# A change to a kernel

A Trainium2 kernel in Tile for eight cores. Each change is traced through the code before it is run; then its result is given, and at the end why.

## The inputs

From the reference program:

~~~python
D_MODEL = 4096
BATCH = 1
SEQ = 256
DEPTH = 1
MIX_WIDTH = 2 * D_MODEL
D_SSM = MIX_WIDTH // 2
SSM_HEADDIM = 64
SSM_HEADS = D_SSM // SSM_HEADDIM
SSM_GROUPS = 8
SSM_HEADS_PER_GROUP = SSM_HEADS // SSM_GROUPS
SSM_STATE = 128
SSM_CHUNK = 128
D_XBC = D_SSM + 2 * SSM_GROUPS * SSM_STATE
D_LRU = MIX_WIDTH - D_SSM
LRU_BLOCK = 256
LRU_HEADS = D_LRU // LRU_BLOCK
LRU_C = 8.0
CONV_WIDTH = 4
NORM_EPS = 1e-5
DEEPNORM_ALPHA = (2.0 * DEPTH) ** 0.25
DEEPNORM_BETA = (8.0 * DEPTH) ** -0.25
SPLIT_SIZES = (D_SSM, D_XBC, SSM_HEADS, D_LRU, D_LRU)
SPLIT_POINTS = tuple(int(v) for v in np.cumsum(SPLIT_SIZES)[:-1])
D_IN_PROJ = sum(SPLIT_SIZES)
kernel_name = "hymba_style_ssd_rglru_deepnorm"
_first_inputs = setup_float32
_narrow_inputs = setup_float32
~~~

The reference program's inputs, by name, type and shape, before any split over the cores:

~~~text
x: bfloat16 [1, 256, 4096]
w_in: bfloat16 [1, 4096, 18496]
ssd_conv_w: bfloat16 [1, 4, 6144]
ssd_conv_b: bfloat16 [1, 6144]
ssd_dt_bias: bfloat16 [1, 64]
ssd_a_log: bfloat16 [1, 64]
ssd_d: bfloat16 [1, 64]
ssd_norm_w: bfloat16 [1, 4096]
lru_conv_w: bfloat16 [1, 4, 4096]
lru_conv_b: bfloat16 [1, 4096]
lru_wa: bfloat16 [1, 16, 256, 256]
lru_ba: bfloat16 [1, 16, 256]
lru_wx: bfloat16 [1, 16, 256, 256]
lru_bx: bfloat16 [1, 16, 256]
lru_lambda: bfloat16 [1, 4096]
w_out: bfloat16 [1, 8192, 4096]
ln_g: bfloat16 [1, 4096]
ln_b: bfloat16 [1, 4096]
~~~

## The kernel

This version passes the check below. Parts that the changes do not touch are left out, as marked.

~~~python
import ml_dtypes
import numpy as np
import concourse.bass as bass
import concourse.tile as tile
from concourse import mybir
from concourse.libnrt import PhysicalAddress, get_dma_mask_from_physical, logical_to_physical_core_id
A = mybir.ActivationFunctionType
OP = mybir.AluOpType
BF = mybir.dt.bfloat16
F32 = mybir.dt.float32
ALL = ("core_a", "core_b", "hbm")
ALPHA = 2.0 ** 0.25
EPS = 1e-5
S = 256
KT = 32
GROUPS = [list(range(8))]
def input_shard_spec():
    return {
        "w_out": (None, None, ALL),
        "ssd_dt_bias": (None, ALL),
        "ssd_a_log": (None, ALL),
        "ssd_d": (None, ALL),
# ... lines 23 to 32 left out
    }
def _consts(nc):
    bf = ml_dtypes.bfloat16
    s = np.arange(128)[:, None]
# ... lines 37 to 53 left out
def kernel(tc: tile.TileContext, ins: dict, outs: list) -> None:
# ... lines 55 to 67 left out
    ):
        ident = cp.tile([128, 128], BF, name="ident")
        pid = nc.sync.partition_id()
        bc_off = pid * 128 + (pid % 2) * 896 + 4096
        def bank(name, tag, shape=(128, 512), dt_=F32):
            return po.tile(list(shape), dt_, name=name, tag=tag)
        xT = cp.tile([128, 16, S], BF, name="xT")
        xG = cp.tile([128, 16, S], BF, name="xG")
        ev_s = cp.tile([128, 8, 1024], BF, name="evs")
        ev_l = cp.tile([128, 8, 1024], BF, name="evl")
        stg = [cp.tile([128, 8, 2], F32, name=f"stg{h}") for h in range(2)]
        og = [cp.tile([128, 8, wd], BF, name=f"og{h}") for h, wd in enumerate((512, 256, 256))]
        bcx = cp.tile([128, 2, 256], BF, name="bcx")
        def xk(kt):
            return xT[:, kt, :] if kt < 16 else xG[:, kt - 16, :]
        xcs = [None] * 4
        def x_chunk(c, eng, split=1):
            t = rp.tile([128, 2, 512], BF, name="xc", tag="xc", bufs=2)
            w_ = 512 // split
            for i in range(split):
                eng.dma_start(out=t[:, :, i * w_:(i + 1) * w_],
                              in_=x[0, :, c * 512 + i * w_:c * 512 + (i + 1) * w_].rearrange("(h p) c -> p h c", p=128))
            xcs[c] = t
        with tc.collective(replica_groups=GROUPS, sems=9,
                           shared_outs=[ev_s[:], ev_l[:], stg[0][:], stg[1][:], og[0][:], og[1][:], og[2][:], bcx[:],
                                        xG[:]]) as cc, \
                tc.manual_schedule(engines={mybir.EngineType.Pool}):
            def gather(i, dst, src, pattern):
                inc = cc.remote_dma_broadcast_einops(dst, src, remote_sem=cc.sems[i], repeat=pattern)
                cc.wait_inc(cc.sems[i], inc, acquire=[dst])
            def place(arm):
                r = arm.logical % 8
                return r, [logical_to_physical_core_id(arm.logical - r + i, arm.node_id_4) for i in range(8)]
            def put(arm, phys, r, to, dst, src, sem):
                pa_ = PhysicalAddress.from_phys(phys[to], arm.node_id_4)
                cc.remote_dma(dst, src, remote_sem=cc.sems[sem], pid=pa_.pnc, routing_id=pa_.rid,
                              dma_engine_mask=get_dma_mask_from_physical(phys[r], phys[to]))
            def engines(phys, r, to):
                return bin(get_dma_mask_from_physical(phys[r], phys[to])).count("1")
            nc.scalar.dma_start(out=ident[:], in_=c_id[:, :])
            x_chunk(0, nc.scalar, 2)
            x_chunk(1, nc.scalar)
            depth = 4
            stream = []
            def load(dst, src):
                d = nc.sync.dma_start(out=dst, in_=src)
                stream.append(d.ins)
                if len(stream) > 16:
                    tc.add_manual_dep(d.ins, stream[-1 - depth].name,
                                      mybir.DependencyInfo(mybir.DependencyClass.Sync, mybir.DependencyReason.DATA),
                                      reason="bounded load queue")
            def w_block(c, off, split=1):
                t = wp.tile([128, 4, 512], BF, name="w", tag="w")
                n = 4 // split
                for i in range(split):
                    r0 = c * 512 + i * n * 128
                    load(
                        t[:, i * n:(i + 1) * n, :],
                        w_in[0, r0:r0 + n * 128, bass.ds(pid * 512 + off, 512)].rearrange("(k p) c -> p k c", p=128))
                return t
            def wo_block(b):
                t = wp.tile([128, 4, 512], BF, name="wo", tag="w")
                load(
                    t[:], w_out[0, b * 512:(b + 1) * 512, :].rearrange("(k p) c -> p k c", p=128))
                return t
            def bc_block(c, k0=0, k1=4, t=None):
                if t is None:
                    t = wp.tile([128, 4, 256], BF, name="wbc", tag="wbc", bufs=4)
                load(
                    t[:, k0:k1, :],
                    w_in[0, c * 512 + k0 * 128:c * 512 + k1 * 128, bass.ds(bc_off + 4096, 256)].rearrange(
                        "(k p) c -> p k c", p=128))
                return t
            prow = cp.tile([66, 128], BF, name="prow")
            dcol8 = cp.tile([8, 1], BF, name="dcol8")
            hb = cp.tile([128, 2, 8], BF, name="hb")
            cw, cb_ = ins["ssd_conv_w"], ins["ssd_conv_b"]
            def params_a(pid):
                dma = nc.gpsimd.dma_start
                for k in range(4):
                    dma(out=prow[k * 4:(k + 1) * 4, :],
                        in_=cw[0, k, bass.ds(pid * 512, 512)].rearrange("(j c) -> j c", c=128))
                off = pid * 128 + (pid % 2) * 896 + 4096
                for k in range(4):
                    dma(out=prow[16 + 2 * k:18 + 2 * k, :],
                        in_=cw[0, k, bass.ds(off, 256)].rearrange("(t c) -> t c", c=128))
                dma(out=prow[24:28, :], in_=cb_[0, bass.ds(pid * 512, 512)].rearrange("(j c) -> j c", c=128))
                dma(out=prow[28:30, :], in_=cb_[0, bass.ds(off, 256)].rearrange("(t c) -> t c", c=128))
            def params_b():
                dma = nc.gpsimd.dma_start
                dma(out=prow[30:34, :], in_=ins["ssd_norm_w"][0, :].rearrange("(j c) -> j c", c=128))
                dma(out=prow[34:50, :], in_=ins["lru_conv_w"][0, :, :].rearrange("k (j c) -> (k j) c", c=128))
                dma(out=prow[50:54, :], in_=ins["lru_conv_b"][0, :].rearrange("(j c) -> j c", c=128))
                dma(out=prow[54:58, :], in_=ins["lru_ba"][0, :, :].rearrange("h (j c) -> (h j) c", c=128))
                dma(out=prow[58:62, :], in_=ins["lru_bx"][0, :, :].rearrange("h (j c) -> (h j) c", c=128))
                dma(out=prow[62:66, :], in_=ins["lru_lambda"][0, :].rearrange("(j c) -> j c", c=128))
                dma(out=dcol8[:], in_=ins["ssd_d"][0, :].unsqueeze(1))
                dma(out=hb[:, 0, :], in_=ins["ssd_dt_bias"][0:1, :].to_broadcast([128, 8]))
                dma(out=hb[:, 1, :], in_=ins["ssd_a_log"][0:1, :].to_broadcast([128, 8]))
            wdt = cp.tile([128, KT, 8], BF, name="wdt")
            sel = cp.tile([24, 1024], BF, name="sel")
            e8 = cp.tile([8, 512], BF, name="e8")
            masks = cp.tile([128, 512 + 256], BF, name="masks")
            mask0 = masks[:, 0:512]
            cmask = masks[:, 512:768]
            lng = cp.tile([128, 2, 512], BF, name="lng")
            xres = cp.tile([128, 2, 512], BF, name="xres")
            wga = cp.tile([128, 2, 2, 256], BF, name="wga")
            wgx = cp.tile([128, 2, 2, 256], BF, name="wgx")
            params_b()
            wxs, wls, wzs, wbs = [], [], [], []
            for c in range(4):
                if c == 0:
                    t0 = wp.tile([128, 4, 512], BF, name="w", tag="w")
                    t1 = wp.tile([128, 4, 512], BF, name="w", tag="w")
                    t2 = wp.tile([128, 4, 512], BF, name="w", tag="w")
                    tb = None
                    for i in range(2):
                        def half(t, off):
                            load(t[:, 2 * i:2 * i + 2, :],
                                 w_in[0, i * 256:(i + 1) * 256, bass.ds(pid * 512 + off, 512)].rearrange(
                                     "(k p) c -> p k c", p=128))
                        half(t0, 4096)
                        tb = bc_block(0, 2 * i, 2 * i + 2, tb)
                        half(t1, 10304)
                        if i == 0:
                            xo = rp.tile([128, 2, 256], BF, name="xo", bufs=1)
                            load(xo[:], x[0, :, bass.ds(pid * 256 + 2048, 256)].rearrange("(h p) c -> p h c", p=128))
                        half(t2, 0)
                    wxs.append(t0)
                    wls.append(t1)
                    wzs.append(t2)
                    wbs.append(tb)
                    continue
                wxs.append(w_block(c, 4096))
                if c + 1 < 4:
                    x_chunk(c + 1, nc.sync)
                wbs.append(bc_block(c))
                wls.append(w_block(c, 10304))
                wzs.append(w_block(c, 0))
            load(wdt[:], w_in[0, :, bass.ds(pid * 8 + 10240, 8)].rearrange("(k p) c -> p k c", p=128))
            load(e8[:], c_e8[:, :])
            wbs += [bc_block(c) for c in range(4, 8)]
            load(sel[:], c_sel[:, :])
            load(masks[:], c_mk[:, :])
            wxs += [w_block(c, 4096) for c in range(4, 8)]
            wzs += [w_block(c, 0) for c in range(4, 8)]
            for h in range(2):
                load(wga[:, h], ins["lru_wa"][0, h].rearrange("(k p) c -> p k c", p=128))
                load(wgx[:, h], ins["lru_wx"][0, h].rearrange("(k p) c -> p k c", p=128))
            wls += [w_block(c, 10304) for c in range(4, 8)]
            wlg = [w_block(c, 14400) for c in range(8)]
            wo_tiles = [wo_block(b) for b in range(16)]
            load(xres[:], x[0, :, bass.ds(pid * 512, 512)].rearrange("(h p) c -> p h c", p=128))
            load(lng[:, 0, :], ins["ln_g"][0:1, :].to_broadcast([128, 512]))
            load(lng[:, 1, :], ins["ln_b"][0:1, :].to_broadcast([128, 512]))
            warm = cp.tile([128, 512], BF, name="warm")
            nc.vector.memset(warm[:], 0.0)
            wps = bank("wps", "t")
            for _ in range(6):
                nc.tensor.matmul(wps[:], lhsT=warm[:, 0:128], rhs=warm[:], start=True, stop=True, skip_group_check=True)
            ones = cp.tile([128, 1], BF, name="ones")
            nc.vector.memset(ones[:], 1.0 / 512.0)
            identf = cp.tile([128, 128], F32, name="identf")
            nc.vector.tensor_copy(identf[:], ident[:])
            mhalf = cp.tile([128, 2], F32, name="mhalf")
            nc.vector.memset(mhalf[:], -0.5)
            epsc = cp.tile([128, 1], F32, name="epsc")
            nc.vector.memset(epsc[:], EPS)
            ps_bc = bank("psbc", "b", (128, 2, 256))
            ps_x = [pa.tile([128, 2, 256], F32, name=f"psx{i}", tag="x") for i in range(2)]
            ps_lx = [pa.tile([128, 2, 256], F32, name=f"pslx{i}", tag="l") for i in range(2)]
            ps_z = [pa.tile([128, 2, 256], F32, name=f"psz{i}", tag="z") for i in range(2)]
            def transposes(c):
                tp = bank("tp", "t", (128, 4, 256), BF)
                for k in range(4):
                    for h in range(2):
                        nc.tensor.transpose(tp[:, k, h * 128:(h + 1) * 128], xcs[c][:, h, k * 128:(k + 1) * 128], ident[:])
                if c == 0:
                    for k in range(4):
                        (nc.vector.tensor_copy if k % 2 == 0 else nc.scalar.copy)(xT[:, k, :], tp[:, k, :])
                    return
                nc.vector.tensor_copy(xT[:, 4 * c:4 * c + 2, :], tp[:, 0:2, :])
                nc.scalar.copy(xT[:, 4 * c + 2:4 * c + 4, :], tp[:, 2:4, :])
            def mm2(ps, n, w_, kt):
                for j in range(n):
                    nc.tensor.matmul(ps[j // 2][:, j % 2, :], lhsT=w_[:, kt % 4, j * 128:(j + 1) * 128], rhs=xk(kt),
                                     start=kt == 0 and j % 2 == 0, stop=kt == KT - 1, skip_group_check=True)
            def projdt(kt):
                for h in range(2):
                    nc.tensor.matmul(ps_dt[:, h * 8:(h + 1) * 8], lhsT=xk(kt)[:, h * 128:(h + 1) * 128],
                                     rhs=wdt[:, kt, :], start=kt == 0 and h == 0, stop=kt == KT - 1,
                                     skip_group_check=True)
            pcol = cp.tile([128, 66], F32, name="pcol")
            dcol = cp.tile([128, 4], F32, name="dcol")
            def col(i):
                return pcol[:, i:i + 1]
            ea = kp.tile([128, 8], F32, name="ea")
            c8 = cp.tile([128, 4], F32, name="c8")
            transposes(0)
            for c in range(4):
                for k in range(4):
                    kt = 4 * c + k
                    mm2(ps_x, 4, wxs[c], kt)
                    mm2([ps_bc], 2, wbs[c], kt)
                    mm2(ps_lx, 4, wls[c], kt)
                    mm2(ps_z, 4, wzs[c], kt)
                    if k == 1 and c + 1 < 4:
                        transposes(c + 1)
                    if k == 2 and c == 0:
                        tpo = bank("tpo", "t", (128, 2, 256), BF)
                        for q in range(2):
                            for h in range(2):
                                nc.tensor.transpose(tpo[:, q, h * 128:(h + 1) * 128], xo[:, h, q * 128:(q + 1) * 128],
                                                    ident[:])
                        xown = kp.tile([128, 2, 256], BF, name="xown")
                        nc.vector.tensor_copy(xown[:], tpo[:])
# ... lines 285 to 291 left out
            for j in range(4):
                nc.tensor.matmul(dps[:, j:j + 1], lhsT=e8[:, j * 128:(j + 1) * 128], rhs=dcol8[:], start=j == 0,
                                 stop=j == 3, skip_group_check=True)
            nc.vector.tensor_copy(dcol[:], dps[:])
            nc.scalar.activation(ea[:], hb[:, 1, :], A.Exp)
            nc.scalar.activation(c8[:], pcol[:, 62:66], A.Softplus, scale=-1.0)
            nc.vector.tensor_scalar(out=c8[:], in0=c8[:], scalar1=-8.0, scalar2=None, op0=OP.mult)
            ps_dt = bank("psdt", "t")
            for kt in range(KT):
                projdt(kt)
            for kt in range(16, KT):
                mm2([ps_bc], 2, wbs[kt // 4], kt)
            with tc.manual_schedule(engines={mybir.EngineType.Activation}):
                dt = kp.tile([128, 2, 8], F32, name="dt")
                dtb = kp.tile([128, 2, 8], F32, name="dtb")
                nc.vector.tensor_tensor(out=dtb[:], in0=ps_dt[:, 0:16].rearrange("p (h r) -> p h r", h=2),
                                        in1=hb[:, 0, :].unsqueeze(1).to_broadcast([128, 2, 8]), op=OP.add)
                nc.scalar.activation(dt[:], dtb[:], A.Softplus)
                adt = kp.tile([128, 2, 8], F32, name="adt")
                nc.vector.scalar_tensor_tensor(out=adt[:], in0=dt[:], scalar=-1.0,
                                               in1=ea[:].unsqueeze(1).to_broadcast([128, 2, 8]), op0=OP.mult, op1=OP.mult)
                asp = kp.tile([128, 2, 3, 8], BF, name="asp")
                res1 = kp.tile([128, 2, 8], F32, name="res1")
                res2 = kp.tile([128, 2, 8], F32, name="res2")
# ... lines 316 to 319 left out
                nc.vector.tensor_copy(asp[:, :, 2, :], res2[:])
                aps = bank("aps", "t", (24, 256), BF)
                for h in range(2):
                    nc.tensor.transpose(aps[:, h * 128:(h + 1) * 128], asp[:, h].rearrange("p a b -> p (a b)"), ident[:])
                adtT = kp.tile([24, 256], BF, name="adtT")
                nc.vector.tensor_copy(adtT[:], aps[:])
                cv = kp.tile([128, 6, 256], F32, name="cv", tag="B6")
                xbc = kp.tile([128, 6, 256], BF, name="xbc")
                def conv(tiles):
                    for dst, src, wcol, bcol in tiles:
                        nc.scalar.activation(dst, src, A.Identity, scale=wcol(3), bias=bcol)
                    for d in (1, 2, 3):
                        for dst, src, wcol, _ in tiles:
                            nc.vector.scalar_tensor_tensor(out=dst[:, d:256], in0=src[:, 0:256 - d], scalar=wcol(3 - d),
                                                           in1=dst[:, d:256], op0=OP.mult, op1=OP.add)
                conv([(cv[:, 4 + t, :], ps_bc[:, t, :], lambda k, t=t: col(16 + k * 2 + t), col(28 + t))
                      for t in range(2)])
                nc.scalar.activation(xbc[:, 4:6, :], cv[:, 4:6, :], A.Silu)
                for arm in tc.SwitchCoreId([mybir.EngineType.Pool], n=512):
                    r, phys = place(arm)
                    odd = r % 2
                    put(arm, phys, r, r, bcx[:, odd, :], xbc[:, 4 + odd, :], 7)
                    put(arm, phys, r, r ^ 1, bcx[:, odd, :], xbc[:, 5 - odd, :], 7)
                    cc.wait_inc(cc.sems[7], engines(phys, r, r) + engines(phys, r ^ 1, r), acquire=[bcx[:]],
                                expected_ns=3000)
                for kt in range(16, KT):
                    mm2(ps_x, 4, wxs[kt // 4], kt)
                e0 = kp.tile([128, 8, 256], BF, name="e0", tag="e0")
                e1 = kp.tile([128, 8, 128], BF, name="e1", tag="e1")
                for q in range(4):
                    rps = bank("rps", "bt"[q % 2], (128, 2, 256))
                    for i in range(2):
                        nc.tensor.matmul(rps[:, i, :], lhsT=sel[:, (2 * q + i) * 128:(2 * q + i + 1) * 128], rhs=adtT[:],
                                         start=i == 0, stop=True, skip_group_check=True)
                    seg0 = rp.tile([128, 512], F32, name="seg0", tag="seg0")
                    nc.vector.tensor_tensor_scan(out=seg0[:], data0=rps[:].rearrange("p a b -> p (a b)"), data1=mask0,
                                                 initial=0.0, op0=OP.add, op1=OP.mult)
                    seg1 = rp.tile([128, 2, 128], F32, name="seg1", tag="seg1")
                    for i in range(2):
                        nc.vector.tensor_tensor_scan(out=seg1[:, i, :], data0=rps[:, i, 128:256], data1=mask0[:, 0:128],
                                                     initial=0.0, op0=OP.add, op1=OP.mult)
                    nc.scalar.activation(e0[:, 2 * q:2 * q + 2, :].rearrange("p a b -> p (a b)"), seg0[:], A.Exp)
                    nc.scalar.activation(e1[:, 2 * q:2 * q + 2, :], seg1[:], A.Exp)
                for j0 in (0, 2):
                    conv([(cv[:, j, :], ps_x[j // 2][:, j % 2, :], lambda k, j=j: col(k * 4 + j), col(24 + j))
                          for j in (j0, j0 + 1)])
                    nc.scalar.activation(xbc[:, j0:j0 + 2, :], cv[:, j0:j0 + 2, :], A.Silu)
                cbp = bank("cbp", "b")
                nc.tensor.matmul(cbp[:, 0:256], lhsT=bcx[:, 0, 0:128], rhs=bcx[:, 1, :], start=True, stop=True,
                                 skip_group_check=True)
                nc.tensor.matmul(cbp[:, 256:384], lhsT=bcx[:, 0, 128:256], rhs=bcx[:, 1, 128:256], start=False, stop=True,
                                 skip_group_check=True)
                cbm = kp.tile([128, 384], BF, name="cbm")
                nc.vector.tensor_tensor(out=cbm[:, 0:256], in0=cbp[:, 0:256], in1=cmask, op=OP.mult)
                nc.vector.tensor_tensor(out=cbm[:, 256:384], in0=cbp[:, 256:384], in1=cmask[:, 0:128], op=OP.mult)
                xtp = pa.tile([128, 2, 512], BF, name="xtp", tag="x")
                for h in range(2):
                    for j in range(4):
                        nc.tensor.transpose(xtp[:, h, j * 128:(j + 1) * 128], xbc[:, j, h * 128:(h + 1) * 128], ident)
                xdt = kp.tile([128, 2, 8, 64], BF, name="xdt")
# ... lines 380 to 382 left out
                m0 = kp.tile([128, 8, 256], BF, name="m0", tag="m0")
                m1 = kp.tile([128, 8, 128], BF, name="m1")
                for q in range(4):
                    r2 = slice(2 * q, 2 * q + 2)
                    nc.vector.tensor_tensor(out=m0[:, r2, :], in0=e0[:, r2, :],
                                            in1=cbm[:, 0:256].unsqueeze(1).to_broadcast([128, 2, 256]), op=OP.mult)
                    nc.vector.tensor_tensor(out=m1[:, r2, :], in0=e1[:, r2, :],
                                            in1=cbm[:, 256:384].unsqueeze(1).to_broadcast([128, 2, 128]), op=OP.mult)
                for kt in range(16, KT):
                    mm2(ps_z, 4, wzs[kt // 4], kt)
                sz = kp.tile([128, 4, 256], F32, name="sz", tag="sz")
                for i in range(2):
                    nc.scalar.activation(sz[:, 2 * i:2 * i + 2, :], ps_z[i][:], A.Silu)
                yg = kp.tile([128, 4, 256], F32, name="yg", tag="yg")
                sq = kp.tile([128, 4, 256], BF, name="sq", tag="sq")
                for j in range(4):
                    yps = pa.tile([128, 256], F32, name="yps", tag="x")
# ... lines 400 to 415 left out
                rstd = kp.tile([128, 2], F32, name="rstd")
                nc.vector.tensor_scalar(out=rstd[:], in0=msp[:], scalar1=EPS, scalar2=None, op0=OP.add)
                nc.gpsimd.tensor_tensor(out=rstd[:], in0=rstd[:], in1=mhalf[:], op=OP.pow)
                rsb = bank("rsb", "b", (128, 256))
                for h in range(2):
                    nc.tensor.matmul(rsb[:, h * 128:(h + 1) * 128], lhsT=rstd[:, h:h + 1].to_broadcast([128, 128]),
                                     rhs=identf[:], start=h == 0, stop=True, skip_group_check=True)
                mixs = kp.tile([128, 4, 256], BF, name="mixs", tag="mix")
                for j in range(4):
                    nc.vector.scalar_tensor_tensor(out=mixs[:, j, :], in0=yg[:, j, :], scalar=col(30 + j), in1=rsb[:],
                                                   op0=OP.mult, op1=OP.mult)
                for kt in range(16, KT):
                    mm2(ps_lx, 4, wls[kt // 4], kt)
                u32 = kp.tile([128, 4, 256], F32, name="u32")
                u = kp.tile([128, 4, 256], BF, name="u")
                for j0 in (0, 2):
                    conv([(u32[:, j, :], ps_lx[j // 2][:, j % 2, :], lambda k, j=j: col(34 + k * 4 + j), col(50 + j))
                          for j in (j0, j0 + 1)])
                    nc.scalar.copy(u[:, j0:j0 + 2, :], u32[:, j0:j0 + 2, :])
                gather(0, ev_s[:], mixs[:].rearrange("p a b -> p (a b)"), "R p f -> S p R f")
                gr = kp.tile([128, 4, 256], F32, name="gr")
                gi = kp.tile([128, 4, 256], F32, name="gi", tag="B6")
                for (wg, bias0, dst) in ((wga, 54, gr), (wgx, 58, gi)):
                    for h in range(2):
                        gp = pa.tile([128, 2, 256], F32, name="gp", tag="x")
                        for jo in range(2):
                            for ki in range(2):
                                nc.tensor.matmul(gp[:, jo, :], lhsT=wg[:, h, ki, jo * 128:(jo + 1) * 128],
                                                 rhs=u[:, 2 * h + ki, :], start=jo == 0 and ki == 0, stop=ki == 1,
                                                 skip_group_check=True)
                        for jo in range(2):
                            nc.scalar.activation(dst[:, 2 * h + jo, :], gp[:, jo, :], A.Sigmoid,
                                                 bias=col(bias0 + 2 * h + jo))
                ps_lg = [pa.tile([128, 2, 256], F32, name=f"pslg{i}", tag="z") for i in range(2)]
                for kt in range(KT):
                    mm2(ps_lg, 4, wlg[kt // 4], kt)
                aa = gr
                th = kp.tile([128, 4, 256], F32, name="th", tag="e0")
                for j in range(4):
                    nc.scalar.activation(th[:, j, :], gr[:, j, :], A.Tanh, scale=c8[:, j:j + 1])
                for j in range(4):
                    nc.scalar.activation(aa[:, j, :], gr[:, j, :], A.Exp, scale=c8[:, j:j + 1])
                q1 = kp.tile([128, 4, 256], F32, name="q1", tag="m0")
                hh = kp.tile([128, 4, 256], F32, name="hh", tag="yg")
                for i in range(2):
                    p2 = slice(2 * i, 2 * i + 2)
                    nc.scalar.activation(q1[:, p2, :], aa[:, p2, :], A.Square)
                    nc.vector.scalar_tensor_tensor(out=th[:, p2, :], in0=q1[:, p2, :], scalar=1.0, in1=th[:, p2, :],
                                                   op0=OP.add, op1=OP.mult)
                    nc.vector.tensor_tensor(out=gi[:, p2, :], in0=gi[:, p2, :], in1=u32[:, p2, :], op=OP.mult)
                for i in range(2):
                    p2 = slice(2 * i, 2 * i + 2)
                    nc.scalar.activation(th[:, p2, :], th[:, p2, :], A.Sqrt, scale=-1.0)
                    nc.vector.tensor_tensor(out=th[:, p2, :], in0=th[:, p2, :], in1=gi[:, p2, :], op=OP.mult)
                    for j in range(2 * i, 2 * i + 2):
                        nc.vector.tensor_tensor_scan(out=hh[:, j, :], data0=aa[:, j, :], data1=th[:, j, :],
                                                     initial=0.0, op0=OP.mult, op1=OP.add)
                slg = kp.tile([128, 4, 256], F32, name="slg", tag="sz")
                mixl = kp.tile([128, 4, 256], BF, name="mixl", tag="mix")
                for i in range(2):
                    nc.scalar.activation(slg[:, 2 * i:2 * i + 2, :], ps_lg[i][:], A.Silu)
                    nc.vector.tensor_tensor(out=mixl[:, 2 * i:2 * i + 2, :], in0=slg[:, 2 * i:2 * i + 2, :],
                                            in1=hh[:, 2 * i:2 * i + 2, :], op=OP.mult)
                gather(1, ev_l[:], mixl[:].rearrange("p a b -> p (a b)"), "R p f -> S p R f")
                segs = [(0, 0, 512), (1, 0, 256), (1, 256, 512)]
                ps_o = [pa.tile([128, 512], F32, name="pso0", tag="l"), pa.tile([128, 256], F32, name="pso1", tag="l"),
                        bank("pso2", "b", (128, 256))]
                def omm(sg, ev, half, R, j):
                    h, c0, c1 = segs[sg]
                    nc.tensor.matmul(ps_o[sg][:], lhsT=ev[:, R, j * 256 + h * 128:j * 256 + h * 128 + 128],
                                     rhs=wo_tiles[half * 8 + R][:, j, c0:c1], start=half == 0 and R == 0 and j == 0,
                                     stop=half == 1 and R == 7 and j == 3, skip_group_check=True)
                def send_to_rank0(sem, dst, src, rows):
                    for arm in tc.SwitchCoreId([mybir.EngineType.Pool, mybir.EngineType.SP], n=512):
                        r, phys = place(arm)
                        put(arm, phys, r, 0, dst[:, r, :], src, sem)
                        if r == 0:
                            cc.wait_inc(cc.sems[sem], sum(engines(phys, i, 0) for i in range(8)), acquire=[dst])
                            nc.sync.dma_start(out=rows, in_=dst)
                with tc.manual_schedule(engines={mybir.EngineType.DVE, mybir.EngineType.PE}):
                    BOTH = 4
# ... lines 497 to 500 left out
                    for h in range(2):
                        res = kp.tile([128, 512], F32, name=f"res_{h}", tag=("e1", "sq")[h])
                        mine = [sg for sg in range(3) if segs[sg][0] == h]
                        bs = kp.tile([128, len(mine), 6], F32, name=f"bs{h}")
# ... lines 505 to 517 left out
                        mv = kp.tile([128, 2], F32, name=f"mv{h}")
# ... lines 519 to 522 left out
                        gst = kp.tile([128, 2], F32, name=f"gst{h}")
# ... lines 524 to 526 left out
                        va = kp.tile([128, 2], F32, name=f"va{h}")
# ... lines 528 to 531 left out
                        for n, (c0, c1) in enumerate(pieces):
# ... lines 533 to 536 left out
                            ob = kp.tile([128, c1 - c0], BF, name=f"ob{h}{n}")
# ... lines 538 to 542 left out
~~~

## The check

Each version is built for the chip and then run in the instruction-level simulator with its race detector on. The run must end, and the outputs must be finite and agree with the reference within bounds. A version can fail by a data race, a semaphore race, a deadlock, NaN or inf, wrong values, a read of memory that it has not written, or a refusal by the build. The simulator fills memory that was never written with NaN and refuses most reads of bytes that still belong to an earlier tile. Tile gives a tile its slot at its first write; tiles of one tag take their slots in the order in which the code first writes them, while other ready work may be reordered; a deadlock over slots is found when the kernel is built.

## Change 1, to the kernel above

~~~diff
--- before.py
+++ after.py
@@ -106,7 +106,6 @@
                 return bin(get_dma_mask_from_physical(phys[r], phys[to])).count("1")
             nc.scalar.dma_start(out=ident[:], in_=c_id[:, :])
             x_chunk(0, nc.scalar, 2)
-            x_chunk(1, nc.scalar)
             depth = 4
             stream = []
             def load(dst, src):
@@ -180,7 +179,6 @@
                 if c == 0:
                     t0 = wp.tile([128, 4, 512], BF, name="w", tag="w")
                     t1 = wp.tile([128, 4, 512], BF, name="w", tag="w")
-                    t2 = wp.tile([128, 4, 512], BF, name="w", tag="w")
                     tb = None
                     for i in range(2):
                         def half(t, off):
@@ -191,12 +189,9 @@
                         tb = bc_block(0, 2 * i, 2 * i + 2, tb)
                         half(t1, 10304)
                         if i == 0:
-                            xo = rp.tile([128, 2, 256], BF, name="xo", bufs=1)
-                            load(xo[:], x[0, :, bass.ds(pid * 256 + 2048, 256)].rearrange("(h p) c -> p h c", p=128))
-                        half(t2, 0)
+                            x_chunk(1, nc.sync)
                     wxs.append(t0)
                     wls.append(t1)
-                    wzs.append(t2)
                     wbs.append(tb)
                     continue
                 wxs.append(w_block(c, 4096))
@@ -204,18 +199,21 @@
                     x_chunk(c + 1, nc.sync)
                 wbs.append(bc_block(c))
                 wls.append(w_block(c, 10304))
-                wzs.append(w_block(c, 0))
+                wzs.append(w_block(c - 1, 0))
+                if c == 1:
+                    xo = rp.tile([128, 2, 256], BF, name="xo", bufs=1)
+                    load(xo[:], x[0, :, bass.ds(pid * 256 + 2048, 256)].rearrange("(h p) c -> p h c", p=128))
             load(wdt[:], w_in[0, :, bass.ds(pid * 8 + 10240, 8)].rearrange("(k p) c -> p k c", p=128))
             load(e8[:], c_e8[:, :])
-            wbs += [bc_block(c) for c in range(4, 8)]
             load(sel[:], c_sel[:, :])
             load(masks[:], c_mk[:, :])
-            wxs += [w_block(c, 4096) for c in range(4, 8)]
-            wzs += [w_block(c, 0) for c in range(4, 8)]
+            wls += [w_block(c, 10304) for c in range(4, 8)]
+            wbs += [bc_block(c) for c in range(4, 8)]
             for h in range(2):
                 load(wga[:, h], ins["lru_wa"][0, h].rearrange("(k p) c -> p k c", p=128))
                 load(wgx[:, h], ins["lru_wx"][0, h].rearrange("(k p) c -> p k c", p=128))
-            wls += [w_block(c, 10304) for c in range(4, 8)]
+            wxs += [w_block(c, 4096) for c in range(4, 8)]
+            wzs += [w_block(c, 0) for c in range(3, 8)]
             wlg = [w_block(c, 14400) for c in range(8)]
             wo_tiles = [wo_block(b) for b in range(16)]
             load(xres[:], x[0, :, bass.ds(pid * 512, 512)].rearrange("(h p) c -> p h c", p=128))
@@ -237,16 +235,21 @@
             ps_bc = bank("psbc", "b", (128, 2, 256))
             ps_x = [pa.tile([128, 2, 256], F32, name=f"psx{i}", tag="x") for i in range(2)]
             ps_lx = [pa.tile([128, 2, 256], F32, name=f"pslx{i}", tag="l") for i in range(2)]
-            ps_z = [pa.tile([128, 2, 256], F32, name=f"psz{i}", tag="z") for i in range(2)]
             def transposes(c):
+                if c == 0:
+                    for g in range(2):
+                        tp = bank("tp0", "t", (128, 2, 256), BF) if g == 0 else pa.tile([128, 2, 256], BF, name="tp0", tag="z")
+                        for k in range(2):
+                            for h in range(2):
+                                nc.tensor.transpose(tp[:, k, h * 128:(h + 1) * 128],
+                                                    xcs[0][:, h, (2 * g + k) * 128:(2 * g + k + 1) * 128], ident[:])
+                        nc.vector.tensor_copy(xT[:, 2 * g, :], tp[:, 0, :])
+                        nc.scalar.copy(xT[:, 2 * g + 1, :], tp[:, 1, :])
+                    return
                 tp = bank("tp", "t", (128, 4, 256), BF)
                 for k in range(4):
                     for h in range(2):
                         nc.tensor.transpose(tp[:, k, h * 128:(h + 1) * 128], xcs[c][:, h, k * 128:(k + 1) * 128], ident[:])
-                if c == 0:
-                    for k in range(4):
-                        (nc.vector.tensor_copy if k % 2 == 0 else nc.scalar.copy)(xT[:, k, :], tp[:, k, :])
-                    return
                 nc.vector.tensor_copy(xT[:, 4 * c:4 * c + 2, :], tp[:, 0:2, :])
                 nc.scalar.copy(xT[:, 4 * c + 2:4 * c + 4, :], tp[:, 2:4, :])
             def mm2(ps, n, w_, kt):
@@ -265,16 +268,18 @@
             ea = kp.tile([128, 8], F32, name="ea")
             c8 = cp.tile([128, 4], F32, name="c8")
             transposes(0)
+            ps_z = [pa.tile([128, 2, 256], F32, name=f"psz{i}", tag="z") for i in range(2)]
             for c in range(4):
                 for k in range(4):
                     kt = 4 * c + k
                     mm2(ps_x, 4, wxs[c], kt)
                     mm2([ps_bc], 2, wbs[c], kt)
                     mm2(ps_lx, 4, wls[c], kt)
-                    mm2(ps_z, 4, wzs[c], kt)
+                    if c > 0:
+                        mm2(ps_z, 4, wzs[c - 1], kt - 4)
                     if k == 1 and c + 1 < 4:
                         transposes(c + 1)
-                    if k == 2 and c == 0:
+                    if k == 0 and c == 2:
                         tpo = bank("tpo", "t", (128, 2, 256), BF)
                         for q in range(2):
                             for h in range(2):
@@ -300,6 +305,8 @@
             for kt in range(KT):
                 projdt(kt)
             for kt in range(16, KT):
+                mm2(ps_lx, 4, wls[kt // 4], kt)
+            for kt in range(16, KT):
                 mm2([ps_bc], 2, wbs[kt // 4], kt)
             with tc.manual_schedule(engines={mybir.EngineType.Activation}):
                 dt = kp.tile([128, 2, 8], F32, name="dt")
@@ -323,27 +330,6 @@
                     nc.tensor.transpose(aps[:, h * 128:(h + 1) * 128], asp[:, h].rearrange("p a b -> p (a b)"), ident[:])
                 adtT = kp.tile([24, 256], BF, name="adtT")
                 nc.vector.tensor_copy(adtT[:], aps[:])
-                cv = kp.tile([128, 6, 256], F32, name="cv", tag="B6")
-                xbc = kp.tile([128, 6, 256], BF, name="xbc")
-                def conv(tiles):
-                    for dst, src, wcol, bcol in tiles:
-                        nc.scalar.activation(dst, src, A.Identity, scale=wcol(3), bias=bcol)
-                    for d in (1, 2, 3):
-                        for dst, src, wcol, _ in tiles:
-                            nc.vector.scalar_tensor_tensor(out=dst[:, d:256], in0=src[:, 0:256 - d], scalar=wcol(3 - d),
-                                                           in1=dst[:, d:256], op0=OP.mult, op1=OP.add)
-                conv([(cv[:, 4 + t, :], ps_bc[:, t, :], lambda k, t=t: col(16 + k * 2 + t), col(28 + t))
-                      for t in range(2)])
-                nc.scalar.activation(xbc[:, 4:6, :], cv[:, 4:6, :], A.Silu)
-                for arm in tc.SwitchCoreId([mybir.EngineType.Pool], n=512):
-                    r, phys = place(arm)
-                    odd = r % 2
-                    put(arm, phys, r, r, bcx[:, odd, :], xbc[:, 4 + odd, :], 7)
-                    put(arm, phys, r, r ^ 1, bcx[:, odd, :], xbc[:, 5 - odd, :], 7)
-                    cc.wait_inc(cc.sems[7], engines(phys, r, r) + engines(phys, r ^ 1, r), acquire=[bcx[:]],
-                                expected_ns=3000)
-                for kt in range(16, KT):
-                    mm2(ps_x, 4, wxs[kt // 4], kt)
                 e0 = kp.tile([128, 8, 256], BF, name="e0", tag="e0")
                 e1 = kp.tile([128, 8, 128], BF, name="e1", tag="e1")
                 for q in range(4):
@@ -360,10 +346,72 @@
                                                      initial=0.0, op0=OP.add, op1=OP.mult)
                     nc.scalar.activation(e0[:, 2 * q:2 * q + 2, :].rearrange("p a b -> p (a b)"), seg0[:], A.Exp)
                     nc.scalar.activation(e1[:, 2 * q:2 * q + 2, :], seg1[:], A.Exp)
-                for j0 in (0, 2):
-                    conv([(cv[:, j, :], ps_x[j // 2][:, j % 2, :], lambda k, j=j: col(k * 4 + j), col(24 + j))
-                          for j in (j0, j0 + 1)])
-                    nc.scalar.activation(xbc[:, j0:j0 + 2, :], cv[:, j0:j0 + 2, :], A.Silu)
+                cv = kp.tile([128, 6, 256], F32, name="cv", tag="B6")
+                xbc = kp.tile([128, 6, 256], BF, name="xbc")
+                def conv(tiles, after):
+                    for dst, src, wcol, bcol in tiles:
+                        nc.scalar.activation(dst, src, A.Identity, scale=wcol(3), bias=bcol)
+                    for n in range(0, len(tiles), 2):
+                        for d in (1, 2, 3):
+                            for dst, src, wcol, _ in tiles[n:n + 2]:
+                                nc.vector.scalar_tensor_tensor(out=dst[:, d:256], in0=src[:, 0:256 - d],
+                                                               scalar=wcol(3 - d), in1=dst[:, d:256], op0=OP.mult,
+                                                               op1=OP.add)
+                        after(n)
+                u32 = kp.tile([128, 4, 256], F32, name="u32", tag="u32")
+                u = kp.tile([128, 4, 256], BF, name="u")
+                conv([(u32[:, j, :], ps_lx[j // 2][:, j % 2, :], lambda k, j=j: col(34 + k * 4 + j), col(50 + j))
+                      for j in range(4)],
+                     lambda n: nc.scalar.copy(u[:, n:n + 2, :], u32[:, n:n + 2, :]))
+                conv([(cv[:, 4 + t, :], ps_bc[:, t, :], lambda k, t=t: col(16 + k * 2 + t), col(28 + t))
+                      for t in range(2)],
+                     lambda n: nc.scalar.activation(xbc[:, 4:6, :], cv[:, 4:6, :], A.Silu))
+                for arm in tc.SwitchCoreId([mybir.EngineType.Pool], n=512):
+                    r, phys = place(arm)
+                    odd = r % 2
+                    put(arm, phys, r, r, bcx[:, odd, :], xbc[:, 4 + odd, :], 7)
+                    put(arm, phys, r, r ^ 1, bcx[:, odd, :], xbc[:, 5 - odd, :], 7)
+                    cc.wait_inc(cc.sems[7], engines(phys, r, r) + engines(phys, r ^ 1, r), acquire=[bcx[:]],
+                                expected_ns=3000)
+                gr = kp.tile([128, 4, 256], F32, name="gr")
+                gi = kp.tile([128, 4, 256], F32, name="gi", tag="m0")
+                for (wg, bias0, dst) in ((wga, 54, gr), (wgx, 58, gi)):
+                    for h in range(2):
+                        gp = pa.tile([128, 2, 256], F32, name="gp", tag="l")
+                        for jo in range(2):
+                            for ki in range(2):
+                                nc.tensor.matmul(gp[:, jo, :], lhsT=wg[:, h, ki, jo * 128:(jo + 1) * 128],
+                                                 rhs=u[:, 2 * h + ki, :], start=jo == 0 and ki == 0, stop=ki == 1,
+                                                 skip_group_check=True)
+                        for jo in range(2):
+                            nc.scalar.activation(dst[:, 2 * h + jo, :], gp[:, jo, :], A.Sigmoid,
+                                                 bias=col(bias0 + 2 * h + jo))
+                aa = gr
+                th = kp.tile([128, 4, 256], F32, name="th", tag="yg")
+                for j in range(4):
+                    nc.scalar.activation(th[:, j, :], gr[:, j, :], A.Tanh, scale=c8[:, j:j + 1])
+                for j in range(4):
+                    nc.scalar.activation(aa[:, j, :], gr[:, j, :], A.Exp, scale=c8[:, j:j + 1])
+                q1 = kp.tile([128, 4, 256], F32, name="q1", tag="sz")
+                hh = kp.tile([128, 4, 256], F32, name="hh", tag="u32")
+                for i in range(2):
+                    p2 = slice(2 * i, 2 * i + 2)
+                    nc.scalar.activation(q1[:, p2, :], aa[:, p2, :], A.Square)
+                    nc.vector.scalar_tensor_tensor(out=th[:, p2, :], in0=q1[:, p2, :], scalar=1.0, in1=th[:, p2, :],
+                                                   op0=OP.add, op1=OP.mult)
+                    nc.vector.tensor_tensor(out=gi[:, p2, :], in0=gi[:, p2, :], in1=u32[:, p2, :], op=OP.mult)
+                for i in range(2):
+                    p2 = slice(2 * i, 2 * i + 2)
+                    nc.scalar.activation(th[:, p2, :], th[:, p2, :], A.Sqrt, scale=-1.0)
+                    nc.vector.tensor_tensor(out=th[:, p2, :], in0=th[:, p2, :], in1=gi[:, p2, :], op=OP.mult)
+                    for j in range(2 * i, 2 * i + 2):
+                        nc.vector.tensor_tensor_scan(out=hh[:, j, :], data0=aa[:, j, :], data1=th[:, j, :],
+                                                     initial=0.0, op0=OP.mult, op1=OP.add)
+                for kt in range(16, KT):
+                    mm2(ps_x, 4, wxs[kt // 4], kt)
+                conv([(cv[:, j, :], ps_x[j // 2][:, j % 2, :], lambda k, j=j: col(k * 4 + j), col(24 + j))
+                      for j in range(4)],
+                     lambda n: nc.scalar.activation(xbc[:, n:n + 2, :], cv[:, n:n + 2, :], A.Silu))
                 cbp = bank("cbp", "b")
                 nc.tensor.matmul(cbp[:, 0:256], lhsT=bcx[:, 0, 0:128], rhs=bcx[:, 1, :], start=True, stop=True,
                                  skip_group_check=True)
@@ -388,7 +436,7 @@
                                             in1=cbm[:, 0:256].unsqueeze(1).to_broadcast([128, 2, 256]), op=OP.mult)
                     nc.vector.tensor_tensor(out=m1[:, r2, :], in0=e1[:, r2, :],
                                             in1=cbm[:, 256:384].unsqueeze(1).to_broadcast([128, 2, 128]), op=OP.mult)
-                for kt in range(16, KT):
+                for kt in range(12, KT):
                     mm2(ps_z, 4, wzs[kt // 4], kt)
                 sz = kp.tile([128, 4, 256], F32, name="sz", tag="sz")
                 for i in range(2):
@@ -424,52 +472,10 @@
                 for j in range(4):
                     nc.vector.scalar_tensor_tensor(out=mixs[:, j, :], in0=yg[:, j, :], scalar=col(30 + j), in1=rsb[:],
                                                    op0=OP.mult, op1=OP.mult)
-                for kt in range(16, KT):
-                    mm2(ps_lx, 4, wls[kt // 4], kt)
-                u32 = kp.tile([128, 4, 256], F32, name="u32")
-                u = kp.tile([128, 4, 256], BF, name="u")
-                for j0 in (0, 2):
-                    conv([(u32[:, j, :], ps_lx[j // 2][:, j % 2, :], lambda k, j=j: col(34 + k * 4 + j), col(50 + j))
-                          for j in (j0, j0 + 1)])
-                    nc.scalar.copy(u[:, j0:j0 + 2, :], u32[:, j0:j0 + 2, :])
                 gather(0, ev_s[:], mixs[:].rearrange("p a b -> p (a b)"), "R p f -> S p R f")
-                gr = kp.tile([128, 4, 256], F32, name="gr")
-                gi = kp.tile([128, 4, 256], F32, name="gi", tag="B6")
-                for (wg, bias0, dst) in ((wga, 54, gr), (wgx, 58, gi)):
-                    for h in range(2):
-                        gp = pa.tile([128, 2, 256], F32, name="gp", tag="x")
-                        for jo in range(2):
-                            for ki in range(2):
-                                nc.tensor.matmul(gp[:, jo, :], lhsT=wg[:, h, ki, jo * 128:(jo + 1) * 128],
-                                                 rhs=u[:, 2 * h + ki, :], start=jo == 0 and ki == 0, stop=ki == 1,
-                                                 skip_group_check=True)
-                        for jo in range(2):
-                            nc.scalar.activation(dst[:, 2 * h + jo, :], gp[:, jo, :], A.Sigmoid,
-                                                 bias=col(bias0 + 2 * h + jo))
                 ps_lg = [pa.tile([128, 2, 256], F32, name=f"pslg{i}", tag="z") for i in range(2)]
                 for kt in range(KT):
                     mm2(ps_lg, 4, wlg[kt // 4], kt)
-                aa = gr
-                th = kp.tile([128, 4, 256], F32, name="th", tag="e0")
-                for j in range(4):
-                    nc.scalar.activation(th[:, j, :], gr[:, j, :], A.Tanh, scale=c8[:, j:j + 1])
-                for j in range(4):
-                    nc.scalar.activation(aa[:, j, :], gr[:, j, :], A.Exp, scale=c8[:, j:j + 1])
-                q1 = kp.tile([128, 4, 256], F32, name="q1", tag="m0")
-                hh = kp.tile([128, 4, 256], F32, name="hh", tag="yg")
-                for i in range(2):
-                    p2 = slice(2 * i, 2 * i + 2)
-                    nc.scalar.activation(q1[:, p2, :], aa[:, p2, :], A.Square)
-                    nc.vector.scalar_tensor_tensor(out=th[:, p2, :], in0=q1[:, p2, :], scalar=1.0, in1=th[:, p2, :],
-                                                   op0=OP.add, op1=OP.mult)
-                    nc.vector.tensor_tensor(out=gi[:, p2, :], in0=gi[:, p2, :], in1=u32[:, p2, :], op=OP.mult)
-                for i in range(2):
-                    p2 = slice(2 * i, 2 * i + 2)
-                    nc.scalar.activation(th[:, p2, :], th[:, p2, :], A.Sqrt, scale=-1.0)
-                    nc.vector.tensor_tensor(out=th[:, p2, :], in0=th[:, p2, :], in1=gi[:, p2, :], op=OP.mult)
-                    for j in range(2 * i, 2 * i + 2):
-                        nc.vector.tensor_tensor_scan(out=hh[:, j, :], data0=aa[:, j, :], data1=th[:, j, :],
-                                                     initial=0.0, op0=OP.mult, op1=OP.add)
                 slg = kp.tile([128, 4, 256], F32, name="slg", tag="sz")
                 mixl = kp.tile([128, 4, 256], BF, name="mixl", tag="mix")
                 for i in range(2):
~~~

### Trace

1. The diff, hunk by hunk.
 - Head: `x_chunk(1, nc.scalar)` goes; chunk 1 is loaded by `x_chunk(1, nc.sync)` in the `c == 0` load loop (tag `xc`, 2 slots).
 - Loads: `t2` goes, so `wzs` runs one block late (`w_block(c - 1, 0)`); `xo` loads at `c == 1`; the tail order becomes `wls` 4-7, `wbs` 4-7, gates, `wxs` 4-7, `wzs` 3-7, then `wlg` and `wo` (tags `w`, `wbc`).
 - `transposes(0)`: two half tiles `tp0`, one in PSUM tag `t`, one in `pa` tag `z`; `ps_z` is created afterwards.
 - Main loop: `mm2(ps_z, 4, wzs[c - 1], kt - 4)` for `c > 0`; the `xo` transpose moves to `k == 0 and c == 2`.
 - After `projdt`: `ps_lx` trips 16-31 are placed before those of `ps_bc`.
 - The first `conv`, the `bcx` puts and the `ps_x` trips are removed from before the `rps` loop.
 - After the `rps` loop: new `conv(tiles, after)`, LRU convolution, `ps_bc` convolution, `bcx` puts, gates, LRU scan, `ps_x` trips and convolution. Tags `u32`, `m0`, `yg`, `sz`, `l` are given new tenants.
 - `ps_z` tail becomes `range(12, KT)`; the old LRU block is deleted.

2. Weight lists. `wzs` receives block 0 at c=1, 1 at c=2, 2 at c=3, then 3..7, so `wzs[i]` is block i. In the main loop, c=1 k=0 uses `wzs[0]` with kt 0; c=3 k=3 uses `wzs[2]` with kt 11. The tail starts at kt=12 with `wzs[3]` and ends at kt=31 with `wzs[7]`. That makes 32 trips, `start` on kt 0 and `stop` on kt 31. The list and the trips agree.

3. Load order against use for tag `w`. First writes: x0, l0, x1, l1, z0, x2, l2, z1, x3, l3, z2, l4-7, x4-7, z3-7, lg, wo. PE consumption in the code is x0, l0; x1, l1, z0; and so on, then l4-7, x4-7, z3-7, lg, wo. Each recycled slot belongs to a block consumed earlier in the same order. `wbc` has 4 slots; blocks 4-7 wait for the main loop's 0-3, which need nothing later. No cycle appears in the loads.

4. `xc` and `xo`. Chunk 2 needs chunk 0's slot, released by `transposes(0)`; chunk 3 needs chunk 1's, released by `transposes(1)` at c=0, k=1. `xo` is loaded at c=1 and read at c=2, k=0, between `tp` for chunk 2 and `tp` for chunk 3 in tag `t`. Its gather into `xG` sits in left-out lines 285 to 291; `xG` is first read at kt=16, after the main loop. The readers are supplied.

5. Tag `z`. First writes are `tp0` (g=1), then `psz0` and `psz1` at c=1. `tp0` is read only by the two copies into `xT[:, 2]` and `xT[:, 3]`, neither of which needs `ps_z`. Its slot is then free for `psz1`. Stale written-bits do no harm, since `start` is true for j=0 and j=2 at kt=0, one per bank, and the Trainium skill, page "PSUM — Partial Sum Buffer", says that such a first matmul clears the bits of its bank and quadrants.

6. Banks available to tags `b` and `t`. `ps_x`, `ps_lx` and `ps_z` each hold two live tiles of 2 x 256 x 4 = 2048 bytes, one bank each, accumulating together in the main loop: six banks. The PSUM page gives 8 banks per partition. That leaves two, one for `b` and one for `t`, even though the pool lines are left out. Tag `b` therefore has exactly one slot.

7. Tenants of `b` in written order: `psbc`, then, by the unchanged line `rps = bank("rps", "bt"[q % 2], (128, 2, 256))`, `rps` for q=0 (`"bt"[0]` is `b`), q=2, then `cbp`, `rsb`, `pso2`. In the old code the readers of `ps_bc`, `conv([(cv[:, 4 + t, :], ps_bc[:, t, :], ...`, stood before the `rps` loop. Now they stand after it. Can `ps_bc` give up its slot before `rps` q=0 is written?

8. A tile is released only after all its accessors. `ps_bc`'s last accessors are the `conv` pieces: on ScalarE `nc.scalar.activation(dst, src, A.Identity, ...)` for t=0,1, then VectorE `scalar_tensor_tensor` reading `src[:, 0:256 - d]`. So the q=0 matmul into `rps` must wait for these ScalarE instructions.

9. Could the scheduler bring the `ps_bc` convolution forward? Its operands (`ps_bc`, `pcol`) are ready once the kt=31 trip ends. However, the whole stretch is inside `with tc.manual_schedule(engines={mybir.EngineType.Activation}):`, read here as holding ScalarE instructions to the written order. In that order ScalarE has: the Softplus for `dt`, then `e0` Exp q=0, `e1` Exp q=0, ... through q=3, then the four Identity pieces of `ps_lx`, the copies to `u`, and only then the Identity pieces of `ps_bc`.

10. Trip q=0 by hand. `e0` Exp needs `seg0`, written by `tensor_tensor_scan` with `data0=rps[:]...`. The scan needs the `sel` matmuls into `rps`. Those need the only `b` slot, held by `ps_bc`. `ps_bc` is released after its Identity pieces, which ScalarE reaches after `e0` Exp q=0. The chain is: Exp q=0 -> scan -> matmul -> slot `b` -> Identity on `ps_bc` -> (ScalarE order) Exp q=0. It is a closed cycle with no way out through q=1: that trip uses `t`, but its Exp also stands behind q=0 on ScalarE.

11. Might tag `b` be granted to a later tenant, or might `ps_bc` be split off? Tiles of one tag take slots in written order, and `ps_bc` was first written at kt=0 in the main loop, long before. It cannot be moved. The cycle depends on no core number and no timing; VectorE's freedom to reorder does not help, because its parts of `conv` follow the Identity writes of `dst`.

12. Remaining places, briefly. `u32` -> `hh` in tag `u32`: `hh` is first written after both `gi` products have read `u32`. `gi` in `m0` is last read by the `th` products, before `m0` is written. `th` in `yg` and `q1` in `sz` are likewise finished before `yg` and `sz`. `gp` in tag `l` follows the readers of `ps_lx`, and `pso0`/`pso1` come later. The `bcx` puts keep their place on the Pool queue between the `xG` gather and `rstd`, with the same increments on `sems[7]`. `conv` with `after` calls the copy after each pair, so `u` and `xbc` pairs are complete when read. None of these adds a fault.

13. Weighing. The one fault found is the slot cycle of steps 7 to 10, and it is met while slots are allocated, so before any simulated value. The only assumption is that `manual_schedule` for Activation fixes the written order; if it did not, ScalarE could run the `ps_bc` pieces early and the rest looks sound. The forecast is a deadlock over PSUM tag `b`, found by the build.

Verdict before the run: it deadlocks (chance of passing: 6 in 100).

### Result

The version deadlocked.

~~~text
concourse.bass_interp.DeadlockException: Deadlock detected!
Tile rps_788 (needed by I-789, InstMatmult from kernel.py::338) is waiting for a slot of tag 'b' of pool 'one' (bufs=1); all of that tag's slots are held by psbc_305.
Tile rps_818 (needed by I-819, InstMatmult from kernel.py::338) is waiting for a slot of tag 't' of pool 'one' (bufs=1); all of that tag's slots are held by rps_798.
Tile pslg0_2700 (needed by I-2702, InstMatmult from kernel.py::257) is waiting for a slot of tag 'z' of pool 'acc' (bufs=2); all of that tag's slots are held by psz0_328, psz1_329.
Tile wo_263 (needed by I-264, InstDMACopy from kernel.py::112) is waiting for a slot of tag 'w' of pool 'wst' (bufs=13); all of that tag's slots are held by w_237, w_239, w_241, w_243, w_245, w_247, w_249, w_251, wo_253, wo_255, wo_257, wo_259, wo_261.
If the tiles on a line above must be live at the same time, raise bufs= for their tag or give some of them another tag.
Core 0, ins I-266, InstDMACopy from kernel.py::112 deadlocked waiting for instruction I-264, InstDMACopy from kernel.py::112 to start in instruction I-266
Core 0, ins I-268, InstDMACopy from kernel.py::112 deadlocked waiting for instruction I-266, InstDMACopy from kernel.py::112 to start in instruction I-268
Core 0, ins I-278, InstDMACopy from kernel.py::112 deadlocked waiting for instruction I-270, InstDMACopy from kernels/t
~~~

## Trying a fix

Steps 7 to 10 found this. `rps_788` is q=0 waiting for tag `b` (bufs=1) under `psbc_305`; `rps_818` waits for `t` behind `rps_798`, likely q=1, stalled by the same cycle. The message is cut. The repair puts every `rps` in `t`, free after `aps`.

~~~diff
--- before.py
+++ after.py
@@ -334,5 +334,5 @@
                 e1 = kp.tile([128, 8, 128], BF, name="e1", tag="e1")
                 for q in range(4):
-                    rps = bank("rps", "bt"[q % 2], (128, 2, 256))
+                    rps = bank("rps", "t", (128, 2, 256))
                     for i in range(2):
                         nc.tensor.matmul(rps[:, i, :], lhsT=sel[:, (2 * q + i) * 128:(2 * q + i + 1) * 128], rhs=adtT[:],
~~~

All four `rps` tiles pass through `t` in turn; each is released by its VectorE scans, and none needs `b`. `psbc` then keeps `b` until its convolution, ahead of `cbp`. Each tile is 2048 bytes, one bank, so space is unchanged. The remaining risk is a fault hidden by the first one: the moved LRU tenants of `u32`, `m0`, `yg`, `sz` and `l`, or left-out lines using `t`. The printed order shows no second cycle. Chance of passing: 88 in 100.

The patched version passed the check.

The run confirms that with all four `rps` tiles in `t` the build completes and the check passes, so the LRU tenants that the forecast named as a risk hid no second fault that the check finds. The patched version was not run on a chip. The patch cures the cycle and keeps the change. It gives up the alternation of two banks: each `rps` now waits for the previous one's scans. By the written order, placing the `ps_bc` convolution before the loop would also break the cycle, at the price of part of the new order; that was not run.

## Why change 1 failed

The deciding rule comes from the description of Tile and from the message's `bufs=1`: a tile that needs a one-slot tag waits until every accessor of the earlier tenant is done. The other half of the cycle is that, inside `tc.manual_schedule` for `Activation`, the ScalarE instructions keep their written order, which is read from the code. Before the change, the convolution of `ps_bc` stood ahead of the `rps` loop, so its slot could be freed without waiting for anything in q=0.

On a chip. The build stops while the instructions are being ordered, so no program exists and nothing reaches a chip.

The trace in hindsight. The forecast was right, and steps 7 to 10 decided it. Step 6 inferred one slot each for `b` and `t` because the pool lines are left out; the message prints `bufs=1` for both. Step 13's open assumption, that `manual_schedule` fixes ScalarE's order, is borne out by the deadlock, though the message does not print that edge. Step 10 said that q=1's Exp stands behind q=0's, which follows from the written order, but what keeps the q=1 tile in `t` is its scans: they write `seg0` and `seg1`, whose tiles are first written in the order of the code. Step 12 found no further fault, and the patched version's pass agrees with it. Step 4's gather into `xG` rested on left-out lines.

To carry over. When a tile's readers are moved past code that allocates from the same tag, and no other slot of that tag can come free, follow the engine held to written order: if an instruction that needs the new tenant's data, directly or through others, precedes the old tenant's reader on it, the slot can never change hands.
